# A change to a kernel

A Trainium2 kernel in raw Bass. Each change is traced through the code before it is run; then its result is given, and at the end why.

## The inputs

From the reference program:

~~~python
D_MODEL = 1024
BATCH = 1
SEQ = 256
DEPTH = 2
HEAD_DIM = 64
N_HEADS = D_MODEL // HEAD_DIM
SB_HEADS = N_HEADS // 2
NSA_HEADS = N_HEADS - SB_HEADS
NSA_KV_GROUPS = 2
FOX_HEADS = N_HEADS
CMP_LEN = 32
CMP_STRIDE = 16
SEL_LEN = 64
SEL_TOP = 16
WINDOW = 512
N_BRANCH = 3
Q_BLOCK = 128
ROPE_THETA = 500000.0
ROT_DIM = HEAD_DIM // 4
D_FF = 256 * ((8 * D_MODEL // 3 + 255) // 256)
CONV_WIDTH = 3
NORM_EPS = 1e-6
N_EVEN = (DEPTH + 1) // 2
N_ODD = DEPTH // 2
SB_W = SB_HEADS * HEAD_DIM
NSA_QW = NSA_HEADS * HEAD_DIM
NSA_KVW = NSA_KV_GROUPS * HEAD_DIM
EVEN_SPLITS = (SB_W, SB_W, SB_W, NSA_QW) + (NSA_KVW,) * 6 + (NSA_HEADS * N_BRANCH,)
EVEN_IN = sum(EVEN_SPLITS)
FOX_W = FOX_HEADS * HEAD_DIM
ODD_SPLITS = (FOX_W, FOX_W, FOX_W, FOX_HEADS)
ODD_IN = sum(ODD_SPLITS)
N_A_LAYERS = DEPTH // 2
N_B_LAYERS = DEPTH - N_A_LAYERS
D_FF_2 = 2816
A_HEADS = 8
A_KEY_DIM = 128
A_VAL_DIM = D_MODEL // A_HEADS
A_FORGET_DIM = A_HEADS * A_KEY_DIM
A_CHUNK = 64
B_GROUPS = 3
def setup_inputs(seed=0):
    out = dict(first_inputs(seed))
    for name, value in second_inputs(seed + 1).items():
        if name != "x":
            out[name + "_2"] = value
    return out
def setup_inputs(seed=0):
    import zlib
    import numpy as np
    out = dict(_drawn_inputs(seed))
    spreads = {}
    factors = {'ev_cmp_pos_k': 8.0, 'ffn_conv_b': 3.286, 'k_gain_2': 4.075, 'b_q_gain_2': 3.897}
    for name, (base, spread) in spreads.items():
        noise = np.random.default_rng([zlib.crc32(name.encode()), seed]).standard_normal(out[name].shape)
        drawn = base * np.exp(spread * noise) if base else spread * noise
        out[name] = jnp.asarray(drawn.astype(out[name].dtype))
    for name, factor in factors.items():
        out[name] = (out[name] * factor).astype(out[name].dtype)
    return out
~~~

## The kernel

This version passes the check below. Parts that the changes do not touch are left out, as marked.

~~~python
import math
from contextlib import ExitStack
import numpy as np
import concourse.bass as bass
from concourse import mybir
P = 128
T = 256
D = 1024
KT = D // P
DFF = 2816
CW = 256
NJ = DFF // CW
# ... lines 13 to 105 left out
def build(nc, A, out, plan=PLAN):
    ctx = ExitStack()
    with ctx:
# ... lines 109 to 111 left out
        def sem(name):
            return ctx.enter_context(nc.semaphore(name))
# ... lines 114 to 117 left out
        xh = sb("xh", [P, KT, T], F32R)
        xl = sb("xl", [P, KT, T], F32R)
# ... lines 120 to 131 left out
        bank = [ctx.enter_context(nc.psum_tensor(f"bank{i}", [P, 512], F32)) for i in range(8)]
        arena_at = nc.sbuf_base
        arena = sb("arena", [P, ARENA])
        dk_r = nc.alloc_sbuf_tensor_at("dk_r", [P, 16, T], F32R, offset=arena_at)
        top = [0]
        def take(*shape, at=None):
            n = int(np.prod(shape))
            o = top[0] if at is None else at
            top[0] = o + n
            assert top[0] <= ARENA, top[0]
            v = arena[:, o:o + n]
            if len(shape) == 2:
                return v.rearrange("p (a b) -> p a b", a=shape[0])
            if len(shape) == 3:
                return v.rearrange("p (a b c) -> p a b c", a=shape[0], b=shape[1])
            return v
# ... lines 148 to 152 left out
        top[0] = 0
        DK, DV = take(24, T), take(2, 3 * D)
        F0 = top[0]
        vec_in = take(3, P)
        top[0] = ARENA - (8 + 6 + 1 + 1) * T
        sq, ssum, ssq, std_b = take(8, T), take(6, T), take(T), take(T)
        top[0] = F0
# ... lines 160 to 169 left out
        chunk_mul = sem("chunk_mul")
# ... lines 171 to 196 left out
        ffn_in, ffn_out = {}, {}
# ... lines 198 to 210 left out
        info = {}
        n_chunk = n_y = n_x = n_ff = n_st = n_xg = n_sq = 0
        def prep(block, y, after=None):
# ... lines 214 to 228 left out
        for pos, b in enumerate(plan):
# ... lines 230 to 284 left out
        def hi_until(act, n):
            while done_hi[0] <= min(n, total_chunks - 1):
                split_hi(act, done_hi[0])
                done_hi[0] += 1
        def lo_until(dve, n):
            while done_lo[0] <= min(n, total_chunks - 1):
                if lo_by[done_lo[0]] == "V":
                    split_lo(dve, nc.vector, done_lo[0])
                done_lo[0] += 1
        def alpha(b):
            return 0.5 if b.startswith("glu") else 1.0
        before = {plan[i + 1] if i + 1 < len(plan) else "end": plan[i] for i in range(len(plan))}
# ... lines 297 to 304 left out
        class Soft:
            def __init__(self, units, ns, late, att, pt, nm, rr, copies, held=(), woven=False):
                self.woven = woven
                self.units, self.ns, self.late, self.att, self.pt, self.nm, self.rr = units, ns, late, att, pt, nm, rr
                self.lag = 2 if late else 1
                self.copies, self.held = copies, held
                self.nr = len(att)
                self.before = {"pe": {}, "dve": {}, "act": {}}
                self.mid = {"pe": {}, "dve": {}, "act": {}}
                self.after = {"pe": {}, "dve": {}, "act": {}}
                self.turn_after, self.step, self.exps_first = {}, {}, set(range(len(units) + 1))
                self.part, self.before_exps = {}, {}
                n, pairs = len(units), 1 + max(un["pair"] for un in units)
                gates = sum(un.get("gate") is not None for un in units)
                adds = {"qk": n * ns, "masked": 2 * n * ns, "max": 2 * n, "exp": 2 * n,
                        "rec": n + gates, "p": 2 * n, "turned": 2 * n * ns, "pt": 2 * n * ns,
                        "pv": n * ns, "oh": pairs - len(held), "o": pairs}
                self.base = {k: soft_total[k] for k in adds}
                for k, m in adds.items():
                    soft_total[k] += m
            def at(self, k, n):
                return soft_sem[k], self.base[k] + n
            def hook(self, where, eng_name, i, eng):
                if i in where[eng_name]:
                    where[eng_name][i](eng)
# ... lines 330 to 333 left out
        def soft_pe(pe, s):
# ... lines 335 to 352 left out
            def turn(j, g):
# ... lines 354 to 356 left out
                for e in range(2):
                    if g == 0:
                        pe.wait_ge(*s.at("p", 2 * j + e + 1))
                    if w >= 1:
                        pe.wait_ge(*s.at("pt", 2 * (w - 1) + e + 1))
# ... lines 362 to 367 left out
            def pv(w):
                u, g = divmod(w, ns)
                un = s.units[u]
                pe.wait_ge(*s.at("pt", 2 * w + 2))
                if un["first"] and g == 0 and un["pair"] >= 2:
                    pe.wait_ge(*s.at("o", un["pair"] - 1))
# ... lines 374 to 386 left out
            for i in range(U + s.lag):
                s.hook(s.before, "pe", i, pe)
                for g in range(ns):
                    if i < U:
                        if s.units[i].get("ready") is not None:
                            pe.wait_ge(*s.units[i]["ready"][g])
# ... lines 393 to 406 left out
        def soft_pool(pool, s):
            for u in range(len(s.units)):
                pool.wait_ge(*s.at("rec", u + 1))
# ... lines 410 to 413 left out
        def soft_dve(dve, s):
            U, ns = len(s.units), s.ns
            nrec = [0]
            def masks(i):
                un = s.units[i]
                if i >= s.nr and not s.woven:
                    dve.wait_ge(*s.at("turned", 2 * ns * (i - s.nr + 1)))
                a = s.att[i % s.nr]
                for g in range(ns):
# ... lines 423 to 425 left out
                    if un.get("wait") is not None:
                        dve.wait_ge(*un["wait"][g])
                    dve.wait_ge(*s.at("qk", w + 1))
                    if i >= s.nr and s.woven:
                        dve.wait_ge(*s.at("turned", 2 * (w - s.nr * ns) + 2))
                    for e in range(2):
                        nc.vector.tensor_tensor(a[e][:, g, :], soft_bank(w, e)[:, 0:384], un["subs"][e][g]["add"],
                                                ALU.add).then_inc(soft_sem["masked"], 1)
                for e in range(2):
                    dve.wait_ge(*s.at("masked", 2 * ns * (i + 1) - 1 + e))
# ... lines 436 to 439 left out
            def rec_step(ins):
                ins.then_inc(soft_sem["rec"], 1)
                nrec[0] += 1
                dve.wait_ge(*s.at("rec", nrec[0]))
            def weights(u):
                un = s.units[u]
                both = s.rr[:, 2 * (u % 4):2 * (u % 4) + 2, :]
                dve.wait_ge(*s.at("exp", 2 * u + 2))
# ... lines 448 to 455 left out
            def pair_low(u):
# ... lines 457 to 459 left out
                if pair < len(s.held):
                    dve.wait_ge(*s.at("pv", ns * (u + 1)))
                    nc.vector.tensor_copy(s.held[pair], soft_out(pair)).then_inc(soft_sem["o"], 1)
                    return
                dve.wait_ge(*s.at("oh", pair + 1 - len(s.held)))
                h, l, src = s.copies(pair, soft_out(pair))
                nc.vector.tensor_tensor(l, src, h.bitcast(F32), ALU.subtract).then_inc(soft_sem["o"], 1)
# ... lines 467 to 485 left out
        def soft_act(act, s):
            U, ns = len(s.units), s.ns
            def pair_out(u):
                un = s.units[u]
                if un["last"] and un["pair"] >= len(s.held):
                    act.wait_ge(*s.at("pv", ns * (u + 1)))
                    h, _, src = s.copies(un["pair"], soft_out(un["pair"]))
                    nc.scalar.activation(h, src, ACT.Copy).then_inc(soft_sem["oh"], 1)
            def exps(u):
                for e in range(2):
                    act.wait_ge(*s.at("max", 2 * u + e + 1))
# ... lines 497 to 500 left out
            def turned(j, parts=None):
                for g in range(ns) if parts is None else parts:
                    w = j * ns + g
                    for e in range(2):
                        act.wait_ge(*s.at("turned", 2 * w + e + 1))
                        if w >= 2:
                            act.wait_ge(*s.at("pv", w - 1))
                        nc.scalar.activation(s.pt[w % 2][e], bank[4 + e][:, 0:384], ACT.Copy).then_inc(soft_sem["pt"], 1)
# ... lines 509 to 551 left out
        def pe_half(pe, n, B, mode, h, width=CW, first=None, tiles=None, acts=None):
            if h == 0:
                wait_split(pe, n)
            wh, wl = slot(n, width, hi), slot(n, width, lo)
            ah, al = (xh, xl) if acts is None else acts
            for k in range(KT):
                if first is not None and h == 0 and k % 2 == 0:
                    pe.wait_ge(xg_new, first + k // 2 + 1)
                if tiles is not None and h == 0:
                    tiles(k)
                if mode == "fm":
                    m = min(P, width - h * P)
                    e = slice(h * P, h * P + m)
                    last = product(B[0:m, h * T:(h + 1) * T], wh[:, k, e], wl[:, k, e], ah[:, k, :], al[:, k, :],
                                   k == 0, k == KT - 1)
                else:
                    tt = slice(h * P, (h + 1) * P)
                    last = product(B[:, h * CW:h * CW + width], ah[:, k, tt], al[:, k, tt], wh[:, k, :], wl[:, k, :],
                                   k == 0, k == KT - 1)
            if h == 1 or (mode == "fm" and width <= P):
                last.then_inc(chunk_mul, 1)
# ... lines 573 to 575 left out
        def pe_part_of(pe, n, B, h, ks, tiles, acts):
            if h == 0 and 0 in ks:
                wait_split(pe, n)
                nc.tensor.matmul(B[:, :], zero16[:, :], zero16[:, :].unsqueeze(1).broadcast_to([1, 4, P]), start=True,
                                 stop=False, skip_group_check=True)
            wh, wl = slot(n, CW, hi), slot(n, CW, lo)
            e = slice(h * P, (h + 1) * P)
            for k in ks:
                tiles(k)
                last = product(B[:, h * T:(h + 1) * T], wh[:, k, e], wl[:, k, e], acts[0][:, k, :], acts[1][:, k, :],
                               False, k == KT - 1, skip_group_check=True)
            if h == 1 and KT - 1 in ks:
                last.then_inc(chunk_mul, 1)
        def pe_residual(pe, b, n0, tiles):
            for i in range(4):
                pe_chunk(pe, n0 + i, bank[4 + i], "fm", tiles=tiles if i == 0 else None)
        def first_xg(b):
            return info[b]["prep"]["xg0"]
        def ff_in(pe, j, par, n, F, first, it=None):
            if first is None:
                pe.wait_ge(ff_read, 2 * (F + j))
            for h in range(2):
                wait_split(pe, n + h, it)
                wh, wl = slot(n + h, of=hi), slot(n + h, of=lo)
                B = bank[2 * par + h]
# ... lines 601 to 607 left out
                last.then_inc(chunk_mul, 1)
        def ff_out(pe, j, par, n, F, it=None, tail=False):
# ... lines 610 to 620 left out
            last.then_inc(chunk_mul, 1)
        LOOPED = (NJ - 1) // 2 - 1
        def pe_ffn(pe, b):
# ... lines 624 to 627 left out
            for y in range(4, 8):
                if y == 6 and b == FINAL:
                    pe.wait_ge(fin_dve, 5)
                if y == 7 and info[b]["prep"]["kind"] != "regain":
                    pe.wait_ge(std_new, info[b]["st"])
# ... lines 633 to 643 left out
        def dve_ff_step(dve, b, j, par, F, first, conv, it=None):
# ... lines 645 to 652 left out
            dve.wait_ge(chunk_mul, c_of)
# ... lines 654 to 662 left out
            if conv is not None:
                layer, G = conv
                C = 3 * (G + j)
# ... lines 666 to 687 left out
            nc.vector.tensor_tensor(gl[:, par, :, :], ff_g[:, par, :, :], gh[:, par, :, :].bitcast(F32),
                                    ALU.subtract).then_inc(ff_act, 1)
# ... lines 690 to 696 left out
        def act_ff_step(act, b, j, par, F, first, conv, it=None):
# ... lines 698 to 715 left out
            nc.scalar.activation(gh[:, par, :, :], ff_g[:, par, :, :], ACT.Copy).then_inc(gh_ok, 1)
# ... lines 717 to 739 left out
        def dve_prep(dve, b, scale):
            r = info[b]["prep"]
            def low(i):
                dve.wait_ge(xh_new, r["xg0"] + i + 1)
                for e in range(2):
                    t = 2 * i + e
                    last = nc.vector.scalar_tensor_tensor(xl[:, t, :], x[:, t, :], gain_of(b, t),
                                                          xh[:, t, :].bitcast(F32), ALU.mult, ALU.subtract)
                last.then_inc(xg_new, 1)
            for i in range(4):
                xs = x[:, 2 * i:2 * i + 2, :]
                if r["kind"] == "add":
                    kind, val = r["y"][i]
                    dve.wait_ge(y_bank if kind == "y" else chunk_mul, val)
# ... lines 754 to 756 left out
                    else:
                        nc.vector.scalar_tensor_tensor(xs, y, scale, xs, ALU.mult, ALU.add).then_inc(x_new, 1)
                if r["kind"] == "add" and r["y"][i][0] == "c" and i < 3:
                    lo_until(dve, r["y"][i][1] + 2)
                if i >= 1 and b != "end" and scale is not None and not outputs_in_xh(r):
                    low(i - 1)
            if scale is None:
                lo_until(dve, 0)
# ... lines 765 to 767 left out
            if b != "end":
                lo_until(dve, info[b]["c0"] + (2 if r["kind"] == "regain" else 1))
            if b == "end" or r["kind"] == "regain":
# ... lines 771 to 773 left out
            nc.vector.tensor_tensor(ssum[:, 0:4, :], sq[:, 0:4, :], sq[:, 4:8, :], ALU.add).then_inc(sum_step, 1)
            dve.wait_ge(sum_step, s0 + 1)
            nc.vector.tensor_tensor(ssum[:, 4:6, :], ssum[:, 0:2, :], ssum[:, 2:4, :], ALU.add).then_inc(sum_step, 1)
            dve.wait_ge(sum_step, s0 + 2)
            nc.vector.tensor_tensor(ssq[:, :], ssum[:, 4, :], ssum[:, 5, :], ALU.add).then_inc(ssq_new, 1)
            if b == FINAL:
                dve.wait_ge(fin_act, 8)
                nc.vector.tensor_tensor(fin_s[:, 0:4, :], fin_x2[:, 0:4, :], fin_x2[:, 4:8, :], ALU.add).then_inc(fin_dve, 1)
                dve.wait_ge(fin_dve, 1)
                nc.vector.tensor_tensor(fin_s[:, 4:6, :], fin_s[:, 0:2, :], fin_s[:, 2:4, :], ALU.add).then_inc(fin_dve, 1)
                dve.wait_ge(fin_dve, 2)
                nc.vector.tensor_tensor(fin_q, fin_s[:, 4, :], fin_s[:, 5, :], ALU.add).then_inc(fin_dve, 1)
            lo_until(dve, info[b]["c0"] + 3)
        def dve_rs(dve, b):
            st = info[b]["st"]
# ... lines 789 to 798 left out
                nc.vector.tensor_tensor(fin_vb, fin_vb, fin_rb, ALU.mult).then_inc(fin_dve, 1)
                dve.wait_ge(fin_act, 9)
                nc.vector.reciprocal(std_c[:, :], fin_vc)
                nc.vector.reciprocal(std_b[:, :], fin_vb).then_inc(fin_dve, 1)
                dve.wait_ge(fin_dve, 7)
                nc.vector.tensor_tensor(rs_c[:, :], std_c[:, :], fin_rc, ALU.mult)
                nc.vector.tensor_tensor(rs_b[:, :], std_b[:, :], fin_rb, ALU.mult).then_inc(rs_new, 1)
                dve.wait_ge(rs_new, st)
                return
            nc.vector.reciprocal(rs_c[:, :], std_c[:, :])
# ... lines 809 to 821 stand in the diff
                hi_until(act, r["y"][2][1] + 2 if b != "end" else total_chunks - 1)
            if b == "end":
                return
            if b == FINAL:
                act.wait_ge(vec_ok, 4)
            if info[b]["c0"] > 0:
                act.wait_ge(chunk_mul, info[b]["c0"] - (2 if r["kind"] == "add" and not outputs_in_xh(r) else 0))
            if b == plan[0]:
                hi_until(act, 0)
            for i in range(4):
                if r["kind"] != "regain":
                    act.wait_ge(x_new, r["x0"] + i + 1)
                for e in range(2):
                    t = 2 * i + e
                    last = nc.scalar.activation(xh[:, t, :], x[:, t, :], ACT.Copy, scale=gain_of(b, t))
                last.then_inc(xh_new, 1)
            hi_until(act, info[b]["c0"] + (2 if r["kind"] == "regain" else 1))
            if r["kind"] == "regain":
# ... lines 840 to 846 left out
            hi_until(act, info[b]["c0"] + 3)
# ... lines 848 to 854 left out
        def make_even():
            top[0] = 0
# ... lines 857 to 870 left out
            m0 = top[0]
            LK, AZ = take(8, 384), take(8, 384)
            top[0] = m0
            att = [[take(1, 384) for _ in range(2)] for _ in range(3)]
            pt = [[take(384) for _ in range(2)] for _ in range(2)]
            NM, RR = take(8, 2), take(8, 4)
# ... lines 877 to 879 left out
            top[0] = max(top[0], m0 + 2 * 8 * 384)
            consts, C, const_in = block_consts("even")
# ... lines 882 to 905 left out
            units = []
# ... lines 907 to 917 left out
            soft = Soft(units, 1, True, att, pt, NM, RR, lambda p, y: (xh[:, 4 + p, :], xl[:, 4 + p, :], y))
# ... lines 919 to 922 left out
            def pe_part(pe):
                for c in range(12):
# ... lines 925 to 931 left out
                    B = bank[c % 4]
                    if c in (9, 10):
# ... lines 934 to 943 left out
                        last.then_inc(chunk_mul, 1)
# ... lines 945 to 966 left out
                pe.wait_ge(const_in, 16)
# ... lines 968 to 993 left out
                for i, h in enumerate(sb_heads):
                    pe.wait_ge(lk_ok, i + 1)
                    B, L = bank[h], LK[:, h, :]
# ... lines 997 to 1027 left out
                pe_residual(pe, "even", n0 + 12, lambda k: pe.wait_ge(*soft.at("o", k - 3)) if k >= 4 else None)
            def dve_part(dve):
                dve.wait_ge(const_in, 16)
# ... lines 1031 to 1033 left out
                for c in range(11):
# ... lines 1035 to 1037 left out
                    dve.wait_ge(chunk_mul, n0 + c + 1)
                    B = bank[c % 4][:, :].rearrange("p (e t) -> p e t", e=2)
# ... lines 1040 to 1055 left out
                for i in range(2):
                    kv = KCV[:, i, :].rearrange("p (c l) -> p l c", l=16)
                    for hf in range(2):
                        pe_b = PEK[:, i, 16 * hf:16 * hf + 16].unsqueeze(2).broadcast_to([P, 16, N_CMP])
                        nc.vector.tensor_tensor(BLK[:, i, 16 * hf:16 * hf + 16, 0:N_CMP], kv[:, :, hf:hf + N_CMP], pe_b,
                                                ALU.add).then_inc(blk_ok, 1)
# ... lines 1062 to 1065 left out
                for i, (src, buf, n, g) in enumerate(ropes):
# ... lines 1067 to 1076 left out
                    nc.vector.tensor_tensor(buf, buf, t, ALU.add).then_inc(rope, 1)
                for i, h in enumerate(sb_heads):
                    dve.wait_ge(z_ln, i // 2 + 1)
                    nc.vector.scalar_tensor_tensor(LK[:, h, :], bank[h][:, 0:384], 0.0, AZ[:, h, :],
                                                   ALU.max, ALU.add).then_inc(sp_ok, 1)
                    dve.wait_ge(sp_ok, i + 1)
                    nc.vector.tensor_tensor(LK[:, h, :], LK[:, h, :], C["sb_negkeep"][:, :], ALU.mult).then_inc(lk_ok, 1)
                for i, h in enumerate(sb_heads):
                    dve.wait_ge(a_mm, i + 1)
                    nc.vector.tensor_tensor(LK[:, h, :], bank[h][:, 0:384], C["sb_bias"][:, :], ALU.add).then_inc(am_ok, 1)
# ... lines 1087 to 1093 left out
                for i, p in enumerate(h // 2 for h in sb_heads[::2]):
                    dve.wait_ge(sb_o, i + 1)
                    nc.vector.tensor_tensor(xl[:, p, :], bank[2 * p][:, 0:T], xh[:, p, :].bitcast(F32),
                                            ALU.subtract).then_inc(sb_ol, 1)
# ... lines 1098 to 1118 left out
            def act_part(act):
                act.dma_start(consts, A["consts_even"]).then_inc(const_in, 16)
                for i in range(2):
                    act.dma_start(CW_[:, i, :], A["cmp_w"][i]).then_inc(cmp_in, 16)
                for i in range(2):
                    act.dma_start(PE_[32 * i:32 * i + 32, :], A["cmp_pos"][:, i * P:(i + 1) * P]).then_inc(cmp_in, 16)
                act.wait_ge(rs_new, info["even"]["st"])
                for c in (4, 5, 9, 10, 11):
                    hi_until(act, n0 + c + 2)
                    act.wait_ge(chunk_mul, n0 + c + 1)
                    for t in range(2):
                        if c < 6:
                            last = nc.scalar.activation(SV[:, t, (c - 4) * CW:(c - 3) * CW], bank[c % 4][:, t * CW:(t + 1) * CW],
                                                        ACT.Copy, scale=rs_c[:, t:t + 1])
                        elif c < 11:
                            last = nc.scalar.activation(VSW[:, c - 9, t, :], bank[4 + c - 9][:, t * T + P:(t + 1) * T],
                                                        ACT.Copy, scale=rs_c[:, t:t + 1])
# ... lines 1136 to 1139 left out
                hi_until(act, n0 + 14)
                for i, h in enumerate(sb_heads):
# ... lines 1142 to 1151 left out
                for i, h in enumerate(sb_heads):
                    act.wait_ge(am_ok, i + 1)
                    nc.scalar.activation(LK[:, h, :], LK[:, h, :], ACT.Exp).then_inc(a_ok, 1)
                for i, p in enumerate(h // 2 for h in sb_heads[::2]):
                    act.wait_ge(sb_pv, 2 * i + 2)
                    nc.scalar.activation(xh[:, p, :], bank[2 * p][:, 0:T], ACT.Copy).then_inc(sb_o, 1)
# ... lines 1158 to 1161 left out
                for i in range(4):
                    nc.scalar.activation(PTC[0:N_CMP, 2 * i:2 * i + 2, :], bank[i][0:N_CMP, :].rearrange(
                        "p (h t) -> p h t", h=2), ACT.Copy).then_inc(c_pt, 1)
                soft_act(act, soft)
            return {"pe": pe_part, "dve": dve_part, "act": act_part}
        def make_fox():
            top[0] = 0
            Q, KF, V = take(8, T), take(8, T), take(2, D)
            SEL_IN = take(16)
            LF, AB, CUM, BF = take(T), take(T), take(T), take(1)
            D16 = take(P)
            att = [[take(1, 384) for _ in range(2)] for _ in range(3)]
            pt = [[take(384) for _ in range(2)] for _ in range(2)]
            NM, RR = take(8, 2), take(8, 4)
            consts, C, const_in = block_consts("fox")
            pj_fm, pj_tm = sem("fx_fm"), sem("fx_tm")
            small_in, sel_ok = sem("fx_small_in"), sem("fx_sel_ok")
            f_dve, f_abs = sem("fx_gate_dve"), sem("fx_gate_act")
            cum_t, cum_hi, cum_ok = sem("fx_cum_t"), sem("fx_cum_hi"), sem("fx_cum_ok")
            n0 = info["fox"]["c0"]
            rs2 = rs_b[:, :].unsqueeze(1).broadcast_to([P, 2, T])
            units = []
            for p in range(8):
                units.append({"pair": p, "first": True, "last": True,
                              "cum": [(sel_r[:, h:h + 1].broadcast_to([P, P]), cum_r[:, :]) for h in (2 * p, 2 * p + 1)],
# ... lines 1187 to 1197 stand in the diff
            mid = {0: 5, 2: 8, 4: 11}
            def bank_of(c):
                return bank[3]
            def pe_project(pe, c):
                pe_chunk(pe, n0 + c, bank_of(c), "tm" if group_of(c)[1] == 2 else "fm")
            def dve_project(dve, c, B):
                g, m = group_of(c)
                dve.wait_ge(chunk_mul, n0 + c + 1)
                dst, scale = (Q, DH ** -0.5) if m == 0 else (KF, 1.0)
                nc.vector.scalar_tensor_tensor(dst[:, 2 * g:2 * g + 2, :], B[:, :].rearrange("p (e t) -> p e t", e=2),
                                               scale, rs2, ALU.mult, ALU.mult).then_inc(pj_fm, 1)
            def act_project(act, c, B):
                g = group_of(c)[0]
                act.wait_ge(chunk_mul, n0 + c + 1)
                for t in range(2):
                    last = nc.scalar.activation(V[:, t, g * CW:(g + 1) * CW], B[:, t * CW:(t + 1) * CW],
                                                ACT.Copy, scale=rs_c[:, t:t + 1])
                last.then_inc(pj_tm, 1)
            def of_chunk(c):
                g, m = group_of(c)
                return (pj_tm, g + 1) if m == 2 else (pj_fm, 2 + 2 * g + m)
            def pe_early(i):
                def run(pe):
                    if i % 2 == 0:
                        pe.wait_ge(pj_fm, 3 + i)
                        pe.wait_ge(pj_tm, 1 + i // 2)
                    if i in early:
                        pe.wait_ge(*of_chunk(early[i] - 1))
                        pe_project(pe, early[i])
                return run
            def pe_mid(i):
                def run(pe):
                    pe.wait_ge(*of_chunk(mid[i] - 1))
                    pe_project(pe, mid[i])
                return run
            def take_chunk(eng, until, c, kind, project):
# ... lines 1234 to 1256 stand in the diff
                        pe_stats(pe, "fox")
                    pe_chunk(pe, n0 + c, bank[c], "tm" if c == 3 else "fm", 16 if c == 0 else CW,
                             first_xg("fox") if c == 0 else None)
                pe.wait_ge(f_dve, 3)
                pe.wait_ge(small_in, 16 * 3)
                nc.tensor.matmul(bank[4][:, 0:T], D16[0:16, :], CUM[0:16, :], start=True, stop=True).then_inc(cum_t, 1)
# ... lines 1263 to 1270 stand in the diff
                nc.vector.tensor_tensor(LF[0:16, :], bank[0][0:16, 0:T], rs_b[0:16, :], ALU.mult).then_inc(pj_fm, 1)
                dve.wait_ge(pj_fm, 1)
                nc.vector.tensor_scalar(LF[0:16, :], LF[0:16, :], BF[0:16, :], None, ALU.add).then_inc(f_dve, 1)
                lo_until(dve, n0 + 3)
                dve_project(dve, 1, bank[1])
                dve.wait_ge(f_abs, 3)
                nc.vector.scalar_tensor_tensor(LF[0:16, :], LF[0:16, :], 0.0, AB[0:16, :], ALU.min,
                                               ALU.subtract).then_inc(f_dve, 1)
                dve.wait_ge(f_dve, 2)
                nc.vector.tensor_tensor_scan(CUM[0:16, :], one_c[0:16, :].broadcast_to([16, T]), LF[0:16, :], 0.0, ALU.mult,
                                             ALU.add).then_inc(f_dve, 1)
                lo_until(dve, n0 + 4)
                dve_project(dve, 2, bank[2])
                lo_until(dve, n0 + 5)
                dve.wait_ge(cum_hi, 1)
                nc.vector.tensor_tensor(cum_r[32:48, :], bank[4][32:48, 0:T], cum_r[32:48, :].bitcast(F32),
                                        ALU.subtract).then_inc(cum_ok, 1)
# ... lines 1288 to 1297 stand in the diff
                act.wait_ge(f_abs, 1)
                nc.scalar.activation(AB[0:16, :], AB[0:16, :], ACT.Exp, scale=-1.0).then_inc(f_abs, 1)
                act.wait_ge(f_abs, 2)
                nc.scalar.activation(AB[0:16, :], AB[0:16, :], ACT.Ln, bias=one_c[0:16, :]).then_inc(f_abs, 1)
                act.wait_ge(small_in, 16 * 3)
                nc.scalar.activation(sel_r[:, :], SEL_IN[:, :], ACT.Copy).then_inc(sel_ok, 1)
                act.wait_ge(rs_new, info["fox"]["st"])
                hi_until(act, n0 + 5)
                act_project(act, 3, bank[3])
                act.wait_ge(cum_t, 1)
                nc.scalar.activation(cum_r[:, :], bank[4][:, 0:T], ACT.Copy).then_inc(cum_hi, 1)
                soft_act(act, soft)
            return {"pe": pe_part, "dve": dve_part, "act": act_part}
        def make_hgrn():
            top[0] = 0
            FP, SG, KK, Q, GG = (take(8, T) for _ in range(5))
            LV = [take(8, T) for _ in range(2)]
            V = take(2, D)
            SA, SBt = take(8, T), take(8, P)
            LB, OML = take(8), take(8)
            OSQ, RN, OT = FP, LV[0], LV[1]
            consts, C, const_in = block_consts("hgrn")
            mean_e = take(P)
            mean_ok = sem("hg_mean_ok")
            pj_fm, pj_tm = sem("hg_fm"), sem("hg_tm")
            lb_d, lb_s, lb_o = sem("hg_lb_d"), sem("hg_lb_s"), sem("hg_lb_o")
            sig, gate, lnf, silu, cum = sem("hg_sig"), sem("hg_gate"), sem("hg_ln"), sem("hg_silu"), sem("hg_cum")
# ... lines 1325 to 1329 left out
            n0 = info["hgrn"]["c0"]
            st = info["hgrn"]["st"]
# ... lines 1332 to 1337 left out
            def level_pe(pe, l):
# ... lines 1339 to 1344 left out
                for i, (kind, lv, t, hh) in enumerate(by_level[l]):
# ... lines 1346 to 1348 left out
                    B = bank[4 + g % 3]
                    for k in range(4):
                        hd = 4 * hh + k
                        tt = slice(t * P, (t + 1) * P)
                        if kind == "diag":
                            lhs, rhs = KK[:, hd, tt], Q[:, hd, tt]
                        elif kind == "cross":
# ... lines 1356 to 1360 left out
            def pe_part(pe):
                done = 0
                for c in range(16):
# ... lines 1364 to 1367 left out
                    pe_chunk(pe, n0 + c, bank[c % 4], "tm" if c >= 12 else "fm",
# ... lines 1369 to 1389 left out
                pe_residual(pe, "hgrn", n0 + 16, lambda k: pe.wait_ge(o_l, k // 2 + 1))
            def dve_part(dve):
                rs2 = rs_b[:, :].unsqueeze(1).broadcast_to([P, 2, T])
                nc.vector.memset(mean_e[:, :], 1.0 / P).then_inc(mean_ok, 1)
                def evac(c):
                    lo_until(dve, n0 + c + 2)
                    dve.wait_ge(chunk_mul, n0 + c + 1)
                    B = bank[c % 4][:, :].rearrange("p (e t) -> p e t", e=2)
                    dst = (FP, Q, GG)[c // 4][:, 2 * (c % 4):2 * (c % 4) + 2, :]
                    nc.vector.tensor_tensor(dst, B, rs2, ALU.mult).then_inc(pj_fm, 1)
                nc.vector.tensor_tensor(LB[:, :], vecs[:, ROW_LB:ROW_LB + 8], vecs[:, ROW_LB + 8:ROW_LB + 16],
                                        ALU.subtract).then_inc(lb_d, 1)
                dve.wait_ge(lb_s, 1)
                nc.vector.tensor_scalar(OML[:, :], LB[:, :], -1.0, 1.0, ALU.mult, ALU.add).then_inc(lb_o, 1)
# ... lines 1404 to 1406 left out
                for hd in range(8):
                    dve.wait_ge(sig, 2 * (hd // 2) + 2)
                    nc.vector.tensor_scalar(SG[:, hd, :], SG[:, hd, :], OML[:, hd:hd + 1], LB[:, hd:hd + 1], ALU.mult,
                                            ALU.add).then_inc(gate, 1)
# ... lines 1411 to 1415 left out
                for hd in range(8):
                    nc.vector.tensor_tensor_scan(FP[:, hd, :], one_c[:, :].broadcast_to([P, T]), SG[:, hd, :], 0.0, ALU.mult,
                                                 ALU.add).then_inc(cum, 1)
                dve.wait_ge(cum, 8)
                evac(8)
                def diff(l):
# ... lines 1422 to 1427 left out
                    nc.vector.tensor_tensor(lv[:, :, 0, :], ref, cv[:, :, 0, :], ALU.subtract).then_inc(d_k, 1)
# ... lines 1429 to 1434 left out
                def take_out(l):
                    for i, (kind, lv, t, hh) in enumerate(by_level[l]):
                        g = first_of[l] + i
                        dve.wait_ge(l_mm, g + 1)
                        B = bank[4 + g % 3][:, :].rearrange("p (h t) -> p h t", h=4)
# ... lines 1440 to 1450 left out
                dve.wait_ge(const_in, 16)
# ... lines 1452 to 1461 left out
                def outputs_low(p):
                    dve.wait_ge(o_h, p + 1)
                    two = slice(2 * p, 2 * p + 2)
                    nc.vector.tensor_tensor(xl[:, two, :], OT[:, two, :], xh[:, two, :].bitcast(F32),
                                            ALU.subtract).then_inc(o_l, 1)
# ... lines 1467 to 1477 left out
            def act_part(act):
                act.dma_start(consts, A["consts_hgrn"]).then_inc(const_in, 16)
# ... lines 1480 to 1495 left out
                def v_out(c):
                    act.wait_ge(chunk_mul, n0 + c + 1)
# ... lines 1498 to 1522 left out
                for p in range(4):
                    act.wait_ge(o_g, p + 1)
                    nc.scalar.activation(xh[:, 2 * p:2 * p + 2, :], OT[:, 2 * p:2 * p + 2, :], ACT.Copy).then_inc(o_h, 1)
            def pool_part(pool):
                for l in range(8):
# ... lines 1528 to 1535 left out
                    nc.gpsimd.tensor_tensor(lv[:, :, 1, :], cv[:, :, 1, :], ref, ALU.subtract).then_inc(d_q, 1)
# ... lines 1537 to 1542 left out
        def make_head_norm(tag, dst, gain, tmp_sq, tmp_r, block_c, reverse=False):
            s = {k: sem(f"{tag}_{k}") for k in ("lin", "sqr", "mean", "log", "rec", "done")}
            n0, st = info[tag]["c0"], info[tag]["st"]
            consts, C, const_in = block_c
            def mean(pe, c):
                if c == 0:
                    pe.wait_ge(const_in, 16)
# ... lines 1550 to 1554 left out
            def pe_part(pe):
# ... lines 1556 to 1569 left out
            def dve_part(dve):
                rs2 = rs_b[:, :].unsqueeze(1).broadcast_to([P, 2, T])
                for c in range(12):
                    lo_until(dve, n0 + c + 2)
                    dve.wait_ge(chunk_mul, n0 + c + 1)
                    B = bank[c % 4][:, :].rearrange("p (e t) -> p e t", e=2)
# ... lines 1576 to 1591 left out
            def act_part(act):
                act.dma_start(consts, A["consts_" + tag]).then_inc(const_in, 16)
# ... lines 1594 to 1603 left out
        rel_sent = sem("rel_sent") if "kv" in plan else None
        def make_kv():
# ... lines 1606 to 1608 left out
            consts, C, const_in = block_consts("kv")
            n0 = info["kv"]["c0"]
            lin, sqr, mean_ok, log_ok, rec_ok, done = (sem("kv_" + k) for k in ("lin", "sqr", "mean", "log", "rec", "done"))
            small_in, rel_mm, rel_ok, v_ok = sem("kv_small_in"), sem("kv_rel_mm"), sem("kv_rel_ok"), sem("kv_v")
            def pe_part(pe):
                for c in range(24):
# ... lines 1615 to 1617 left out
                    def mean():
                        if k == 0:
                            pe.wait_ge(const_in, 16)
# ... lines 1621 to 1632 left out
                    if value:
                        if not early:
                            mean()
                        if 6 <= k < 9:
                            g = k - 6
                            if g == 0:
                                pe.wait_ge(small_in, 16 * 3)
# ... lines 1640 to 1647 left out
            def dve_part(dve):
                rs2 = rs_b[:, :].unsqueeze(1).broadcast_to([P, 2, T])
                for k in range(12):
                    lo_until(dve, n0 + 2 * k + 2)
                    dve.wait_ge(chunk_mul, n0 + 2 * k + 1)
# ... lines 1653 to 1659 left out
                    if 6 <= k < 9:
                        g = k - 6
                        dve.wait_ge(small_in, 16 * 3)
                        dve.wait_ge(rel_mm, g + 1)
                        nc.vector.tensor_tensor(RV[0:16, g, :], bank[6 + g % 2][0:16, 0:384], RM[0:16, g, :],
                                                ALU.add).then_inc(rel_ok, 1)
                lo_until(dve, n0 + 25)
            def act_part(act):
                act.dma_start(consts, A["consts_kv"]).then_inc(const_in, 16)
                act.dma_start(HOT[0:32, :, :], A["hot"].rearrange("b (g u) -> b g u", g=3)).then_inc(small_in, 16)
                act.dma_start(RM[0:16, :, :], A["rel_mask"].rearrange("b (g u) -> b g u", g=3)).then_inc(small_in, 16)
                act.dma_start(RB[0:32, :], A["rel_bias"]).then_inc(small_in, 16)
                act.wait_ge(rs_new, info["kv"]["st"])
                for k in range(12):
# ... lines 1674 to 1686 left out
                    act.wait_ge(chunk_mul, n0 + 2 * k + 2)
# ... lines 1688 to 1696 left out
        def make_dilated():
# ... lines 1698 to 1700 left out
            consts, const_in = convv[:, :, :].rearrange("p l c -> p (l c)")[:, 0:P], sem("dilated_const_in")
            att = [[take(3, 384) for _ in range(2)] for _ in range(2)]
            pt = [[take(384) for _ in range(2)] for _ in range(2)]
            REL = take(6, 384)
            NM, RR, QG = take(8, 2), take(8, 4), take(3)
# ... lines 1706 to 1708 left out
            out_h, out_l = dk_r[:, 0:8, :], dk_r[:, 8:16, :]
# ... lines 1710 to 1712 left out
            units = []
# ... lines 1714 to 1720 left out
            soft = Soft(units, 3, True, att, pt, NM, RR, copies, (), True)
# ... lines 1722 to 1731 left out
            def mean(pe, c):
# ... lines 1733 to 1735 left out
                nc.tensor.matmul(mean_bank(c)[:, :], consts, RT[c % 3], start=True, stop=True).then_inc(mean_ok, 1)
            def half(c, h):
                def run(pe):
                    if h == 0 and c >= 5:
                        if c not in (7, 10):
                            pe.wait_ge(lin, {5: 4, 8: 7, 11: 10}.get(c, c))
                        if c in (6, 9):
                            pe.wait_ge(log_ok, c)
                        if c == 10:
                            pe.wait_ge(*soft.at("pt", 12))
                    pe_half(pe, n0 + c, bank_of(c), "fm", h, first=first_xg("dilated") if c == 0 else None)
# ... lines 1747 to 1750 left out
            def take_out(dve, c, lows=True):
                if lows:
                    lo_until(dve, n0 + c + 2)
                dve.wait_ge(chunk_mul, n0 + c + 1)
                if c >= 6:
                    dve.wait_ge(*soft.at("qk", 3 * (2 * (c // 3) - 2)))
# ... lines 1757 to 1781 left out
            def biases_in(sp, p):
# ... lines 1783 to 1785 left out
                for g in range(3):
                    if p >= 1:
                        sp.wait_ge(*soft.at("masked", 6 * (p - 1) + 2 * g + 2))
# ... lines 1789 to 1794 left out
            def dve_mid(i):
                def run(dve):
                    if i in normed:
                        norms(dve, normed[i])
                    if i == 0:
                        lo_until(dve, n0 + 6)
                    for c in at_end.get(i, ()):
                        take_out(dve, c, i > 0)
                        lo_until(dve, n0 + c + 2)
                return run
            def act_mid(i):
                def run(act):
                    if i == 0:
                        hi_until(act, n0 + 7)
                    for c in at_end[i]:
                        squares(act, c)
                return run
            def out_part(c, h, ks):
                def run(pe):
                    if 0 < c and h == 0 and 0 in ks:
                        pe.wait_ge(*soft.at("masked", 48))
                    if c == 0 and h == 0 and 0 in ks:
                        pe.wait_ge(log_ok, 12)
                    pe_part_of(pe, n0 + 12 + c, bank[(3, 0, 1, 2)[c]], h, ks, lambda k: pe.wait_ge(*soft.at("o", k + 1)),
                               (out_h, out_l))
                return run
            def out_parts(*parts):
                def run(pe):
                    for part in parts:
                        out_part(*part)(pe)
                return run
            def end_of(i):
                def run(pe):
                    for c in at_end[i]:
                        project(pe, c)
                return run
            first_two = [(c, h) for c in range(2) for h in range(2)]
# ... lines 1832 to 1843 left out
            def pe_part(pe):
# ... lines 1845 to 1849 left out
                pe.wait_ge(const_in, 16)
# ... lines 1851 to 1856 left out
                for h in range(2):
                    pe_half(pe, n0 + 15, bank[2], "fm", h, acts=(out_h, out_l))
            def dve_part(dve):
# ... lines 1860 to 1865 left out
                soft_dve(dve, soft)
            def act_part(act):
                act.dma_start(consts, A["consts_dilated"]).then_inc(const_in, 16)
# ... lines 1869 to 1876 left out
                soft_act(act, soft)
            return {"pe": pe_part, "dve": dve_part, "act": act_part, "sp": sp_part, "pool": lambda pool: soft_pool(pool, soft)}
        makers = {"even": make_even, "fox": make_fox, "hgrn": make_hgrn, "kv": make_kv, "dilated": make_dilated}
        parts = {b: makers[b]() for b in plan if b in makers}
        block = ctx.enter_context(nc.Block())
        @block.sync
        def _(sp):
            sp.dma_start(ident[:, :], A["ident"]).then_inc(first_in, 16)
            sp.dma_start(vec_in[0:VEC_ROWS, 0, :], A["vec_rows"]).then_inc(first_in, 16)
            for l in range(2):
                sp.dma_start(vec_in[0:CONV_ROWS, 1 + l, :], A["conv_rows"][l]).then_inc(first_in, 16)
            sp.dma_start(x_rows, A["x"].rearrange("(a p) d -> p a d", p=P)).then_inc(x_tok, 16)
# ... lines 1889 to 1898 left out
            for b in plan:
                n = info[b]["c0"]
                if b in ffn_in:
                    wi, wo = ffn_in[b], ffn_out[b]
# ... lines 1903 to 1915 left out
                else:
                    for c, (_, w, c0, width) in enumerate(streams[b]):
                        if width == CW:
                            load(n + c, W[w], c0 // CW)
                        else:
                            load_narrow(n + c, A[w + "_narrow"], width)
                        if b in parts and "sp" in parts[b]:
                            parts[b]["sp"](sp, c)
            sp.wait_ge(out_sent, 16 * 2)
        @block.scalar
# ... lines 1926 to 1933 stand in the diff
                    parts[b]["act"](act)
            act_prep(act, "end")
            for t in range(2):
                for h in range(2):
                    act.wait_ge(vec_t, 4 + 2 * t + h)
                    nc.scalar.activation(sq[:, 4 * t + 2 * h:4 * t + 2 * h + 2, :], bank[2 * t + h][:, :].rearrange(
                        "p (e t) -> p e t", e=2), ACT.Copy).then_inc(sq_new, 1)
                act.wait_ge(sq_new, info["end"]["prep"]["sq0"] + 2 * t + 2)
                act.dma_start(out[t * P:(t + 1) * P, :],
                              sq[:, 4 * t:4 * t + 4, :].rearrange("p k t -> p (k t)")).then_inc(out_sent, 16)
        @block.gpsimd
        def _(pool):
            for b in plan:
                n = info[b]["c0"]
                if b in ffn_in:
                    continue
                if b in parts:
# ... lines 1951 to 1953 left out
                    if "pool" in parts[b]:
                        parts[b]["pool"](pool)
        @block.tensor
        def _(pe):
# ... lines 1958 to 1971 left out
            for b in plan:
                if b in ffn_in:
                    pe_ffn(pe, b)
                else:
                    parts[b]["pe"](pe)
            pe.wait_ge(x_new, info["end"]["prep"]["x0"] + 4)
# ... lines 1978 to 1985 left out
        def _(dve):
# ... lines 1987 to 2000 left out
            dve_prep(dve, plan[0], None)
# ... lines 2002 to 2058 left out
~~~

## The check

Each version is built for the chip and then run in the instruction-level simulator with its race detector on. The run must end, and the outputs must be finite and agree with the reference within bounds. A version can fail by a data race, a semaphore race, a deadlock, NaN or inf, wrong values, a read of memory that it has not written, or a refusal by the build. The simulator fills memory that was never written with NaN and refuses most reads of bytes that still belong to an earlier tile.

## Change 1, to the kernel above

~~~diff
--- before.py
+++ after.py
@@ -809,13 +809,13 @@
             nc.vector.reciprocal(rs_b[:, :], std_b[:, :]).then_inc(rs_new, 1)
             dve.wait_ge(rs_new, st)
         def y_bank_of(b, i):
-            return bank[(3, 0, 1, 2)[i] if info[b]["prep"]["after"] == "dilated" else 4 + i]
+            return bank[(3, 0, 1, 2)[i] if info[b]["prep"]["after"] in ("fox", "dilated") else 4 + i]
         def dve_final(dve):
             for t in range(KT):
                 nc.vector.scalar_tensor_tensor(x[:, t, :], x[:, t, :], vecs[:, GAIN_ROW["final"] + t:GAIN_ROW["final"] + t + 1],
                                                fin_rb, ALU.mult, ALU.mult)
         def outputs_in_xh(r):
-            return r["kind"] == "add" and r["y"][0][0] == "c" and r["after"] != "dilated"
+            return r["kind"] == "add" and r["y"][0][0] == "c" and r["after"] not in ("fox", "dilated")
         def act_prep(act, b):
             r = info[b]["prep"]
             if r["kind"] == "add" and r["y"][0][0] == "c":
@@ -1187,11 +1187,8 @@
                               "subs": [[{"q": Q[pb:pb + DH, p, :], "k": KF[pb:pb + DH, p, :],
                                          "v": [V[:, t, (2 * p + e) * DH:(2 * p + e + 1) * DH] for t in range(2)],
                                          "add": C["causal"][:, :]}] for e, pb in enumerate((0, DH))]})
-            N_HELD = 2
-            HELD = take(N_HELD, T)
-            held_h, held_l = sem("fx_held_h"), sem("fx_held_l")
-            soft = Soft(units, 1, True, att, pt, NM, RR, lambda p, y: (xh[:, p, :], xl[:, p, :], y),
-                        [HELD[:, p, :] for p in range(N_HELD)])
+            out_h, out_l = dk_r[:, 0:8, :], dk_r[:, 8:16, :]
+            soft = Soft(units, 1, True, att, pt, NM, RR, lambda p, y: (out_h[:, p, :], out_l[:, p, :], y))
             def group_of(c):
                 return divmod(c - 1, 3)
             early = {0: 4, 1: 6, 2: 7, 3: 9, 4: 10, 5: 12}
@@ -1234,23 +1231,29 @@
                 until(eng, n0 + c + 2)
                 if (group_of(c)[1] == 2) == kind:
                     project(eng, c, bank_of(c))
-            def held_low(dve):
-                lo_until(dve, n0 + 15)
-                dve.wait_ge(held_h, 1)
-                nc.vector.tensor_tensor(xl[:, 0:N_HELD, :], HELD[:, :, :], xh[:, 0:N_HELD, :].bitcast(F32),
-                                        ALU.subtract).then_inc(held_l, 1)
-            def held_high(act):
-                hi_until(act, n0 + 15)
-                act.wait_ge(*soft.at("o", N_HELD))
-                act.wait_ge(chunk_mul, n0 + 13)
-                nc.scalar.activation(xh[:, 0:N_HELD, :], HELD[:, :, :], ACT.Copy).then_inc(held_h, 1)
+            def out_part(c, h, ks):
+                def run(pe):
+                    if h == 0 and 0 in ks:
+                        pe.wait_ge(*(of_chunk(12) if c == 0 else soft.at("masked", 16)))
+                    pe_part_of(pe, n0 + 13 + c, bank[(3, 0, 1, 2)[c]], h, ks, lambda k: pe.wait_ge(*soft.at("o", k + 1)),
+                               (out_h, out_l))
+                return run
+            def out_parts(*parts):
+                def run(pe):
+                    for part in parts:
+                        out_part(*part)(pe)
+                return run
+            first_two = [(c, h) for c in range(2) for h in range(2)]
             soft.before["pe"] = {i: pe_early(i) for i in range(8)}
             soft.step = {(i, 0): pe_mid(i) for i in mid}
             for where, chunks in ((soft.before, early), (soft.mid, mid)):
                 where["dve"] = {i: lambda dve, c=c: take_chunk(dve, lo_until, c, False, dve_project) for i, c in chunks.items()}
                 where["act"] = {i: lambda act, c=c: take_chunk(act, hi_until, c, True, act_project) for i, c in chunks.items()}
-            soft.before["dve"][6] = held_low
-            soft.before["act"][6] = held_high
+            soft.before["dve"][6] = lambda dve: lo_until(dve, n0 + 15)
+            soft.before["act"][6] = lambda act: hi_until(act, n0 + 15)
+            soft.after["pe"] = {6: out_parts((0, 0, range(2)), (0, 1, range(2))),
+                                7: out_parts((0, 0, (2, 3)), (0, 1, (2, 3)), (1, 0, range(4)), (1, 1, range(4))),
+                                8: out_parts(*[(c, h, (4, 5)) for c, h in first_two])}
             def pe_part(pe):
                 for c in range(4):
                     if c == 2:
@@ -1263,8 +1266,10 @@
                 pe.wait_ge(cum_ok, 1)
                 pe.wait_ge(sel_ok, 1)
                 soft_pe(pe, soft)
-                pe_residual(pe, "fox", n0 + 13,
-                            lambda k: pe.wait_ge(*soft.at("o", k + 1)) if k >= N_HELD else pe.wait_ge(held_l, 1))
+                out_parts(*[(c, h, (k,)) for k in (6, 7) for c, h in first_two])(pe)
+                for c in (2, 3):
+                    for h in range(2):
+                        pe_half(pe, n0 + 13 + c, bank[c - 1], "fm", h, acts=(out_h, out_l))
             def dve_part(dve):
                 dve.wait_ge(chunk_mul, n0 + 1)
                 dve.wait_ge(small_in, 16 * 3)
@@ -1288,10 +1293,6 @@
                 dve.wait_ge(const_in, 16)
                 soft_dve(dve, soft)
             def act_part(act):
-                act.dma_start(consts, A["consts_fox"]).then_inc(const_in, 16)
-                act.dma_start(SEL_IN[:, :], A["selneg"]).then_inc(small_in, 16)
-                act.dma_start(BF[0:16, :], A["b_f"]).then_inc(small_in, 16)
-                act.dma_start(D16[0:16, :], A["dup16"]).then_inc(small_in, 16)
                 hi_until(act, n0 + 3)
                 act.wait_ge(f_dve, 1)
                 nc.scalar.activation(AB[0:16, :], LF[0:16, :], ACT.Abs).then_inc(f_abs, 1)
@@ -1926,8 +1927,10 @@
         def _(act):
             act.wait_ge(const_set, 1)
             act.wait_ge(vec_ok, 3)
-            for b in plan:
+            for pos, b in enumerate(plan):
                 act_prep(act, b)
+                if b in ffn_in and pos + 1 < len(plan) and "act_ahead" in parts.get(plan[pos + 1], {}):
+                    parts[plan[pos + 1]]["act_ahead"](act)
                 if b in ffn_in:
                     ff_loop(act, lambda *a: act_ff_step(act, b, *a), b, done_hi)
                 elif b in parts:
~~~

### Trace

1. The hunks, in the diff's order.
   - `y_bank_of`: for a prep whose `after` is "fox", the residual now comes from banks 3, 0, 1, 2 instead of 4..7.
   - `outputs_in_xh`: false after "fox" as well, which moves the waits in `act_prep` and enables `low(i - 1)` in `dve_prep`.
   - `make_fox`: HELD, `held_h` and `held_l` go; outputs go to `dk_r[:, 0:8, :]` and `dk_r[:, 8:16, :]`; `held` falls back to `()`.
   - `held_low` and `held_high` go; `out_part`, `out_parts`, `first_two` and `soft.after["pe"]` come in; the hooks before step 6 only do `lo_until` / `hi_until`.
   - Fox `pe_part`: `pe_residual` is replaced by `out_parts` for k = 6, 7 and by two `pe_half` chunks on banks 1 and 2.
   - Fox `act_part`: four `act.dma_start` lines go (`consts`, `SEL_IN`, `BF`, `D16`).
   - Scalar block: `for pos, b in enumerate(plan)` with a call of `parts[plan[pos + 1]]["act_ahead"]` where that key exists.

2. Banks of the residual. `out_part` gives chunk c bank `(3, 0, 1, 2)[c]`, so c = 0 goes to bank 3 and c = 1 to bank 0. The last two use `bank[c - 1]`: c = 2 gives bank 1, c = 3 gives bank 2. `y_bank_of` reads 3, 0, 1, 2 for i = 0..3. Writers and reader agree.

3. Chunk counting. Chunk n0+13's last part is h = 1 with `KT - 1` in ks, inside the k = 7 pass; its `chunk_mul` increment comes there. The pass for k = 7 runs (0,0), (0,1), (1,0), (1,1), so n0+13 increments before n0+14. `pe_half` at h = 1 then increments for n0+15 and n0+16. Four increments, in order.

4. Coverage of k. Chunk 0 takes range(2) in after-6, (2, 3) in after-7, (4, 5) in after-8, then 6 and 7. Chunk 1 takes range(4) in after-7, then (4, 5), 6, 7. Each of the eight k is used once per half. With U = 8 and lag 2 the step loop is `range(U + s.lag)`, that is 0..9, so keys 6, 7 and 8 lie inside the loop. The place of the after hook is in left-out lines of `soft_pe`.

5. Overlap of `dk_r` with the arena. `dk_r` sits at `arena_at` and covers 16 * 256 = 4096 fp32 per partition. In `make_fox`, `top[0] = 0` and `Q, KF = take(8, T), take(8, T)` fill words 0..2047 and 2048..4095. So `out_h[:, p, :]` lies exactly on Q's pair p, and `out_l[:, p, :]` on KF's pair p. Is Q of pair p dead when `pair_out` writes it? `pair_out(u)` waits for `s.at("pv", ns * (u + 1))`; the pv of unit u needs "pt", which needs "turned", "p", "exp", "max" and "masked", and "masked" needs "qk" of unit u, a matmul of the same pair. Pair p alone reads Q[:, p], and the projections for pair p are read by that qk. The chain closes it.

6. Banks of chunk 1 against the score banks. Does bank 0 still hold unread scores when the zeroing matmul of `pe_part_of` writes it? For c = 1 the wait is `soft.at("masked", 16)`. Here n = 8, ns = 1, so the total is 2 * 8 * 1 = 16, and all score reads are done. For c = 0 the bank is 3, the projection bank, and `of_chunk(12)` has m = 2, g = 3, giving `(pj_tm, 4)`, the last evacuation. Both are met.

7. Held-free counts. With `held=()`, adds "oh" = 8 and "o" = 8. `pair_low` waits `oh` at pair + 1 and increments "o" once; `lambda k` waits "o" k + 1, at most 8. They match.

8. The removed DMAs. Which waits depended on them? `small_in` is created in `make_fox` by `sem("fx_small_in")`, and it is local to that function. Its increments in the version before the change were the three transfers `SEL_IN`, `BF` and `D16`, 16 each, 48 in all. The waits remain: `dve.wait_ge(small_in, 16 * 3)` near the head of `dve_part`, `pe.wait_ge(small_in, 16 * 3)` before the D16 matmul, and `act.wait_ge(small_in, 16 * 3)` before `sel_r`. `const_in` also keeps `dve.wait_ge(const_in, 16)`.

9. Is there a new issuer? The scalar block calls `parts[plan[pos + 1]]["act_ahead"](act)` only if the key is in the dictionary. The fox return line stands unchanged after the diff: `return {"pe": pe_part, "dve": dve_part, "act": act_part}`. It has no "act_ahead", and the diff defines no function of that name. The test `"act_ahead" in parts.get(...)` is false, so the call is skipped without an error at build. The fox lines are all printed, either in the kernel or in the diff, and none of them increments `small_in`.

10. Following the queues into fox. VectorE passes `dve.wait_ge(chunk_mul, n0 + 1)` once PE finishes chunk 0, then stands at `small_in >= 48` with the value 0. It never issues the first `pj_fm` or `f_dve` increment. ScalarE issues `hi_until(act, n0 + 3)` and stands at `act.wait_ge(f_dve, 1)`. PE issues its four chunks where their weights allow and stands at `pe.wait_ge(f_dve, 3)`. No queue can advance the others. The Trainium skill's page on debugging hangs names this case: an unsatisfiable set of semaphore waits.

11. Could something fail before that point? The banks and `dk_r` accesses of steps 2 to 7 lie after the stop, as does the prep following fox. Before fox the scalar loop is unchanged except for the false test. `BF`, `D16` and `SEL_IN` would be read only past the `small_in` waits, so no read of them is reached. `out_h` slices and the accumulation flags are operands that dilated already issues to the same engines, and removing HELD frees arena space.

12. Weighing. The residual rework closes at each point traced, with the Q/KF overlap closed by the pv wait. The missing transfers are certain on every schedule and are met at fox's first VectorE wait on `small_in`. The forecast is a hang on `fx_small_in`.

Verdict before the run: it deadlocks (chance of passing: 2 in 100).

### Result

The version deadlocked.

~~~text
DeadlockException: Deadlock detected!
simulate(): machine quiescent with 24 timeline(s) still parked — deadlock:
  core 0 I-1490: parked on SemWait { wait: SyncWait { sync_type: semaphore, id: 180, ant_name: Some("fx_gate_dve"), wait_mode: sem_ge_imm, wait_value: Some(1), wait_reg: None }, receive_overhead_ns: 8 }
  core 0 I-14911: parked on SemWait { wait: SyncWait { sync_type: semaphore, id: 178, ant_name: Some("fx_small_in"), wait_mode: sem_ge_imm, wait_value: Some(48), wait_reg: None }, receive_overhead_ns: 7 }
[cut]
~~~

## Trying a fix

Steps 8 to 10 found this: `fx_small_in` is parked at 48 because no transfer raises it, and `fx_gate_dve` at 1 follows. The diff removes the issuer and calls an `act_ahead` that fox never supplies. Defining and returning it restores all four transfers, issued early as intended.

~~~diff
--- before.py
+++ after.py
@@ -1293,4 +1293,9 @@
                 dve.wait_ge(const_in, 16)
                 soft_dve(dve, soft)
+            def act_ahead(act):
+                act.dma_start(consts, A["consts_fox"]).then_inc(const_in, 16)
+                act.dma_start(SEL_IN[:, :], A["selneg"]).then_inc(small_in, 16)
+                act.dma_start(BF[0:16, :], A["b_f"]).then_inc(small_in, 16)
+                act.dma_start(D16[0:16, :], A["dup16"]).then_inc(small_in, 16)
             def act_part(act):
                 hi_until(act, n0 + 3)
@@ -1309,5 +1314,5 @@
                 nc.scalar.activation(cum_r[:, :], bank[4][:, 0:T], ACT.Copy).then_inc(cum_hi, 1)
                 soft_act(act, soft)
-            return {"pe": pe_part, "dve": dve_part, "act": act_part}
+            return {"pe": pe_part, "dve": dve_part, "act": act_part, "act_ahead": act_ahead}
         def make_hgrn():
             top[0] = 0
~~~

The hook now issues three increments of 16 on `small_in` and one on `const_in`, so all fox waits can pass, provided a feed-forward block stands directly before fox. `act_prep` has by then waited for the preceding block's results. The new risk is the arena: the transfers land during the feed-forward block, whose buffers likely start at F0, above fox's. The new residual has also not yet run. A pass is likely. Chance of passing: 80 in 100.

The patched version passed the check.

The run confirms that fox's waits are now met and that the residual rework, which the deadlock had hidden, passes. The patched version was not run on a chip. The patch cures the fault, gives up no part of the change and adds no wait. The forecast's "likely start at F0" is a guess at left-out lines. No printed check keeps fox's arena use below F0, and the hook needs a feed-forward block directly before fox.

## Why change 1 failed

The rule comes from the code: a `wait_ge` passes only when enough increments of its semaphore have arrived. Before the change, fox's `act_part` issued its four transfers unconditionally, ahead of its own waits, so each count was certain to arrive. A lookup that finds no key issues nothing and raises no build error.

A chip would hang too, though no chip run is shown. The skill page on debugging hangs lists an unsatisfiable set of semaphore waits as a usual cause.

The trace in hindsight. The forecast was right, and by the real cause. Steps 8 and 9 decided it, and both hold. Step 10's stops for VectorE and ScalarE match the two printed parked waits; PE's stop is not among the printed lines of the message.

Steps 4, 5 and 6 rest partly on left-out lines of `soft_pe` and on `soft_bank` and `soft_out`. The failing run stops before them and settles none of them. The patched version keeps the new output placement in `dk_r` and the banks 3, 0, 1, 2, and it passed, which supports those closings for the simulator only.

To carry over. When a change moves transfers out of one function behind a lookup such as `"act_ahead" in parts.get(...)`, check that the key is defined and returned, and add up the remaining increments of each semaphore still waited on.
